# A change to a kernel

A Trainium2 kernel in raw Bass. Each change is traced through the code before it is run; then its result is given, and at the end why.

## The reference

~~~python
import jax, jax.numpy as jnp
from jax import lax
import numpy as np
D_MODEL = 1024
BATCH = 1
SEQ = 512
DEPTH = 2
EXPAND = 2
E_WIDTH = EXPAND * D_MODEL
CONV_W = 3
CHUNK = 128
SG_HEADS = 8
SG_HEAD_DIM = E_WIDTH // SG_HEADS
N_MIXERS = 2
N_A = (DEPTH + 1) // 2
N_B = DEPTH // 2
EPS = 1e-6
kernel_name = "hybrid_shortconv_gmlp_adaln_encoder"
def _rmsnorm(x, g):
    xf = x.astype(jnp.float32)
    y = xf * lax.rsqrt(jnp.mean(xf * xf, axis=-1, keepdims=True) + EPS)
    return (y * g.astype(jnp.float32)).astype(x.dtype)
def _layernorm(x, g, b):
    xf = x.astype(jnp.float32)
    mu = jnp.mean(xf, axis=-1, keepdims=True)
    var = jnp.mean(jnp.square(xf - mu), axis=-1, keepdims=True)
    y = (xf - mu) * lax.rsqrt(var + EPS)
    return (y * g.astype(jnp.float32) + b.astype(jnp.float32)).astype(x.dtype)
def _modulation(c, w_mod, b_mod):
    m = jax.nn.silu(c) @ w_mod + b_mod
    shift, scale, gate = jnp.split(m, 3, axis=-1)
    return shift[:, None, :], scale[:, None, :], gate[:, None, :]
def _short_conv_mixer(h, w_in, w_conv, w_out):
    proj = h @ w_in
    z, bg, cg, xh = jnp.split(proj, 4, axis=-1)
    y = cg * xh
    yp = jnp.pad(y, ((0, 0), (1, 1), (0, 0)))
    y = (yp[:, :-2] * w_conv[:, 0] + yp[:, 1:-1] * w_conv[:, 1]
         + yp[:, 2:] * w_conv[:, 2])
    y = bg * y * jax.nn.silu(z)
    return y @ w_out
def _spatial_gating_mixer(h, w_in, ln_g, ln_b, w_s, b_s, w_out):
    bsz, s, _ = h.shape
    proj = h @ w_in
    z = proj[..., :E_WIDTH]
    uv = jax.nn.gelu(proj[..., E_WIDTH:], approximate=False)
    u, v = jnp.split(uv, 2, axis=-1)
    v = _layernorm(v, ln_g, ln_b)
    vc = v.reshape(bsz, s // CHUNK, CHUNK, SG_HEADS, SG_HEAD_DIM)
    sv = jnp.einsum('gpq,bnqge->bnpge', w_s, vc) + b_s.T[None, None, :, :, None]
    sv = sv.reshape(bsz, s, E_WIDTH)
    y = u * sv * jax.nn.silu(z)
    return y @ w_out
def setup_inputs(seed: int = 0) -> dict:
    key = jax.random.key(seed)
    ks = jax.random.split(key, 16)
    f32 = jnp.float32
    D, E = D_MODEL, E_WIDTH
    x = jax.random.normal(ks[0], (BATCH, SEQ, D), f32)
    c = jax.random.normal(ks[1], (BATCH, D), f32)
    norm_g = 1.0 + 0.05 * jax.random.normal(ks[2], (DEPTH, D), f32)
    w_mod = 0.2 * D ** -0.5 * jax.random.normal(ks[3], (DEPTH, D, 3 * D), f32)
    b_mod = 0.02 * jax.random.normal(ks[4], (DEPTH, 3 * D), f32)
    a_w_in = D ** -0.5 * jax.random.normal(ks[5], (N_A, D, 4 * E), f32)
    a_w_conv = CONV_W ** -0.5 * jax.random.normal(ks[6], (N_A, E, CONV_W), f32)
    a_w_out = E ** -0.5 * jax.random.normal(ks[7], (N_A, E, D), f32)
    b_w_in = D ** -0.5 * jax.random.normal(ks[8], (N_B, D, 3 * E), f32)
    b_ln_g = 1.0 + 0.05 * jax.random.normal(ks[9], (N_B, E), f32)
    b_ln_b = 0.02 * jax.random.normal(ks[10], (N_B, E), f32)
    b_w_s = CHUNK ** -0.5 * jax.random.normal(ks[11], (N_B, SG_HEADS, CHUNK, CHUNK), f32)
    b_b_s = 1.0 + 0.1 * jax.random.normal(ks[12], (N_B, SG_HEADS, CHUNK), f32)
    b_w_out = E ** -0.5 * jax.random.normal(ks[13], (N_B, E, D), f32)
    final_g = 1.0 + 0.05 * jax.random.normal(ks[14], (D,), f32)
    return {"x": x, "c": c, "norm_g": norm_g, "w_mod": w_mod, "b_mod": b_mod,
            "a_w_in": a_w_in, "a_w_conv": a_w_conv, "a_w_out": a_w_out,
            "b_w_in": b_w_in, "b_ln_g": b_ln_g, "b_ln_b": b_ln_b,
            "b_w_s": b_w_s, "b_b_s": b_b_s, "b_w_out": b_w_out,
            "final_g": final_g}
def reference(x, c, norm_g, w_mod, b_mod, a_w_in, a_w_conv, a_w_out,
              b_w_in, b_ln_g, b_ln_b, b_w_s, b_b_s, b_w_out, final_g):
    for i in range(DEPTH):
        shift, scale, gate = _modulation(c, w_mod[i], b_mod[i])
        h = _rmsnorm(x, norm_g[i]) * (1.0 + scale) + shift
        j = i // N_MIXERS
        if i % N_MIXERS == 0:
            y = _short_conv_mixer(h, a_w_in[j], a_w_conv[j], a_w_out[j])
        else:
            y = _spatial_gating_mixer(h, b_w_in[j], b_ln_g[j], b_ln_b[j],
                                      b_w_s[j], b_b_s[j], b_w_out[j])
        x = x + gate * y
    return _rmsnorm(x, final_g)
_drawn_inputs = setup_inputs
def setup_inputs(seed=0):
    import zlib
    import numpy as np
    out = dict(_drawn_inputs(seed))
    spreads = {}
    factors = {'norm_g': 5.288, 'b_mod': 3.064, 'b_ln_g': 45.952, 'b_ln_b': 189.746, 'b_b_s': 23.921}
    for name, (base, spread) in spreads.items():
        noise = np.random.default_rng([zlib.crc32(name.encode()), seed]).standard_normal(out[name].shape)
        drawn = base * np.exp(spread * noise) if base else spread * noise
        out[name] = __import__('jax').numpy.asarray(drawn.astype(out[name].dtype))
    for name, factor in factors.items():
        out[name] = (out[name] * factor).astype(out[name].dtype)
    return out
~~~

## The kernel

This version passes the check below. Parts that the changes do not touch are left out, as marked.

~~~python
from contextlib import ExitStack
import numpy as np
import concourse.bass as bass
from concourse import mybir
F32 = mybir.dt.float32
F32R = mybir.dt.float32r
ACT = mybir.ActivationFunctionType
ALU = mybir.AluOpType
P = 128
D = 1024
S = 512
E = 2048
KD = D // P
KE = E // P
NCH = S // P
HALF = S // 2
EPS = 1e-6
SLOT = 1024
RING = 4
N_RSQRT = 6
# ... lines 21 to 29 stand in the diff
W_AOUT = 8 * PAIRS
W_BV = W_AOUT + 4 * DPAIRS
W_BUZ = W_BV + 16
W_BOUT = W_BUZ + 4 * PAIRS
W_END = W_BOUT + 4 * DPAIRS
Q_END = 4 * DPAIRS + 4 * PAIRS + W_END
Q_MINUS_W = Q_END - W_END
START_ORDER = ["s0", "s0", "s0", "s0", 0, "s1", "s1", 2, "s1", "s1", 1, "s2", "s2", "s2", "s2", 3, "s3", "s3", 5, "s3",
               "s3", 4, "m0", 6, "m1", 7, "m2", "m3", 8, 9, 10]
S_AT = [[q for q, what in enumerate(START_ORDER) if what == f"s{kp}"] for kp in range(4)]
# ... lines 40 to 46 left out
C_BMOD = C_NORM + 2 * KD
C_C = C_BMOD + 6 * KD
C_LNG = C_C + KD
# ... lines 50 to 52 left out
N_COL = C_CONV + 3 * KE
def build(nc, stream, xt, cols_d, wst_d, bs_d, out):
    ctx = ExitStack()
    with ctx:
        def sb(name, shape, dt=F32):
            return ctx.enter_context(nc.sbuf_tensor(name, shape, dt))
        def sem(name):
            return ctx.enter_context(nc.semaphore(name))
        raw = sb("raw", [P, RING, SLOT])
        w_hi = sb("w_hi", [P, RING, SLOT], F32R)
        w_lo = sb("w_lo", [P, RING, SLOT], F32R)
        x = sb("x", [P, KD, S])
        h_hi = sb("h_hi", [P, KD, S], F32R)
# ... lines 66 to 73 stand in the diff
        bs_bc = sb("bs_bc", [P, 8 * P])
        tmp = sb("tmp", [P, 4, S])
        work = sb("work", [P, 2, S])
        ssum = sb("ssum", [P, S])
        term = sb("term", [P, 2, P])
        acc = sb("acc", [P, 2, S])
        cols = sb("cols", [P, N_COL])
        silu_c = sb("silu_c", [P, KD])
        mod = sb("mod", [P, 6 * KD])
        amp = sb("amp", [P, 2 * KD])
        small = sb("small", [P, 8, 4])
        bstat = sb("bstat", [P, NCH, 4, 6])
        mv = sb("mv", [P, NCH, 2])
        ident = sb("ident", [P, P])
        minus_half = sb("minus_half", [P, NCH])
# ... lines 89 to 97 stand in the diff
        blocks = sem("blocks")
        cols_in, x_in, ws_in, bs_in = sem("cols_in"), [sem(f"x_in{k}") for k in range(4)], sem("ws_in"), sem("bs_in")
        consts = sem("consts")
        sc_ready = sem("sc_ready")
        acc_used = sem("acc_used")
# ... lines 103 to 108 stand in the diff
        diag_ready, rstd_bc = sem("diag_ready"), sem("rstd_bc")
        rstd_copied = sem("rstd_copied")
        amp_ready = sem("amp_ready")
        h_scaled = sem("h_scaled")
        h_made, h_hi_cut, h_cut = sem("h_made"), sem("h_hi_cut"), sem("h_cut")
        cg_ready, xh_used, sz_ready, bg_used = sem("cg_ready"), sem("xh_used"), sem("sz_ready"), sem("bg_used")
        y_cut = sem("y_cut")
        x_updated = sem("x_updated")
        v_gelu, v_cut = sem("v_gelu"), sem("v_cut")
        u_gelu = sem("u_gelu")
        vn_cut, sv_done, sv_used = sem("vn_cut"), sem("sv_done"), sem("sv_used")
        z_silu = sem("z_silu")
        out_ready, out_sent = sem("out_ready"), sem("out_sent")
        dve_step = sem("dve_step")
        def q_round(q):
# ... lines 124 to 138 stand in the diff
                sp.dma_start(raw[:, q, :], stream[q, :, :]).then_inc(landed[q], 16)
            with sp.Fori(1, Q_END // RING) as r:
                for j in range(RING):
                    sp.wait_ge(consumed, RING * r + (j - RING + 1))
                    sp.dma_start(raw[:, j, :], stream[RING * r + j, :, :]).then_inc(landed[j], 16)
            for n in range(KD):
                half, k = n // DPAIRS, 2 * (n % DPAIRS)
                sp.wait_ge(out_ready, 2 * n + 2)
                at = slice(HALF * half, HALF * (half + 1))
                sp.dma_start(out[:, k:k + 2, at], x[:, k:k + 2, at]).then_inc(out_sent, 16)
            sp.wait_ge(out_sent, 16 * KD)
        @block.gpsimd
        def _(pool):
            pool.memset(ident[:, :], 0.0).then_inc(consts, 1)
            pool.memset(ones[:, :], 1.0).then_inc(consts, 1)
            pool.wait_ge(consts, 2)
            pool.affine_select(out=ident[:, :], in_=ident[:, :], compare_op=ALU.not_equal, fill=1.0, base=0,
# ... lines 156 to 161 stand in the diff
                if k == 0:
                    pool.wait_ge(rstd_copied, 1)
                    for kp in range(1, DPAIRS + 2):
                        if kp > 1:
                            kt = 2 * kp - 3
                            pool.wait_ge(h_hi_cut, kt + 1)
                            pool.wait_ge(h_cut, kt)
                            pool.tensor_tensor(h_lo[:, kt, :], tmp[:, kt % 4, :], h_hi[:, kt, :].bitcast(F32),
                                               ALU.subtract).then_inc(h_cut, 1)
                        for kt in (2 * kp, 2 * kp + 1):
                            if kt < KD:
                                if kt >= 4:
                                    pool.wait_ge(h_cut, kt - 3)
                                pool.tensor_tensor(tmp[:, kt % 4, :], x[:, kt, :], work[:, 1, :],
                                                   ALU.mult).then_inc(h_scaled, 1)
                if k in (0, 2):
                    pool.wait_ge(stat_sum, k + 1)
                    pool.memset(ssum[:, :], 0.0).then_inc(sq_added, 1)
        @block.scalar
# ... lines 181 to 187 stand in the diff
                    act.wait_ge(blocks, 2 * w - (2 * LEAD - FREE))
                act.activation(w_hi[:, slot[0], :], raw[:, slot[1], :], ACT.Copy).then_inc(hi_cut, 1)
            def cut_hi_start(w):
                q = START_ORDER.index(w)
                cut_hi(w, (w % 4, q % 4), q_round(q), first=w < LEAD)
# ... lines 193 to 195 left out
            def h_pair(layer, done, kp, at):
                h_tiles(layer, done, (2 * kp, 2 * kp + 1), at)
            def h_tiles(layer, done, tiles, at):
                for k in tiles:
                    act.wait_ge(h_scaled, done + k + 1)
                    act.activation(tmp[:, k % 4, at], tmp[:, k % 4, at], ACT.Identity,
                                   scale=amp[:, KD * layer + k:KD * layer + k + 1],
# ... lines 203 to 222 stand in the diff
                    cut_hi_start(0)
                    act.wait_ge(h_scaled, 2)
                    act.activation(work[:, 1, :], p_rstd[:, :], ACT.Copy).then_inc(rstd_copied, 1)
# ... lines 226 to 232 left out
            act.dma_start(rs_bc[:, :], wst_d[:, :]).then_inc(ws_in, 16)
            act.dma_start(bs_bc[:, :], bs_d[:, :]).then_inc(bs_in, 16)
            for u in range(2):
                act.wait_ge(blocks, FREE + 9)
                act.wait_ge(h_cut, KD)
                act.activation(tmp[:, 2 + u, :], pp[u][:, :], ACT.Copy).then_inc(cg_ready, 1)
            cut_hi_start(7)
# ... lines 240 to 246 stand in the diff
                for s in range(8):
                    q = A_Q0 + A_W_AT[s]
                    cut_hi(8 * i + (s + LEAD), ((s + LEAD) % 4, q % 4), 48 * i + q_round(q))
                    if s == 2:
                        act.wait_ge(y_cut, 2 * i + FREE)
                        for u in range(2):
                            act.wait_ge(blocks, 16 * i + (FREE + 2 + u + 1))
                            act.activation(tmp[:, 2 + u, :], pp[u][:, :], ACT.Copy).then_inc(cg_ready, 1)
                    if s == 6:
                        for u in range(2):
                            act.wait_ge(blocks, 16 * i + (FREE + 10 + u + 1))
                            act.activation(tmp[:, u, :], pp[u][:, :], ACT.Silu).then_inc(sz_ready, 1)
            def square_x(layer, j):
                for u in range(2):
                    act.wait_ge(x_updated, 2 * j + (X_STEPS * layer + FREE + u + 2))
                    act.wait_ge(sq_added, 2 * j + (SQ_START + SQ_STEPS * layer + 1))
                    act.activation(tmp[:, 2 + u, :], x[:, bass.ds(2 * j + u, 1), :], ACT.Square).then_inc(sq_ready, 1)
            def square_half(layer, half):
                for u in range(2):
                    act.wait_ge(x_updated, X_STEPS * layer + FREE + 1 + 6 + 2 * half + u + 1)
                    if half == 1:
                        act.wait_ge(stat_sum, 2 * layer + 2)
# ... lines 269 to 275 stand in the diff
                for s in range(4):
                    cut_hi_late(j + W_AOUT // 4, s)
# ... lines 278 to 284 stand in the diff
            cut_hi_late(last, 1)
            cut_hi_late(last, 2)
            h_pair(1, KD, 0, halves[0])
# ... lines 288 to 295 left out
            def v_gelus(c, sts, wait):
                for st in sts:
                    act.wait_ge(*wait(st))
                    act.activation(tmp[:, st, :], v_bank(st)[:, :], ACT.Gelu).then_inc(v_gelu, 1)
# ... lines 300 to 309 left out
            with act.Fori(0, PAIRS) as i:
# ... lines 311 to 318 left out
                for u in range(2):
                    act.wait_ge(blocks, 8 * i + (FREE + 2 * W_BUZ + 6 + u + 1))
                    act.activation(tmp[:, u, :], pp[u][:, :], ACT.Silu).then_inc(z_silu, 1)
# ... lines 322 to 329 left out
        def _(pe):
            for s in free_at_start["pe"]:
                pe.sem_inc(s, FREE)
            def unit(out, stationary, rhs_hi, rhs_lo, kts, first, last):
                for n, kt in enumerate(kts):
                    hi, lo = stationary(n)
                    pe.matmul(out, hi, rhs_hi(kt), start=first and n == 0, stop=False)
                    pe.matmul(out, hi, rhs_lo(kt), start=False, stop=False)
                    mm = pe.matmul(out, lo, rhs_hi(kt), start=False, stop=last and n == len(kts) - 1)
                return mm
            def weights(ring, u, width=256):
# ... lines 341 to 352 stand in the diff
            def half_sums(layer, half):
                pe.wait_ge(sq_added, SQ_START + SQ_STEPS * layer + 1 + 6 + half + 1)
                pe.wait_ge(sq_ready, KD + SQUARES * layer + 6 + 2 * half + 2)
                for st in range(2):
                    at = slice(HALF * half + P * st, HALF * half + P * (st + 1))
                    pe.matmul(p_half[half][:, st:st + 1], ssum[:, at], ones[:, 0:1], start=True, stop=False)
                    mm = pe.matmul(p_half[half][:, st:st + 1], work[:, 1, HALF + P * st:HALF + P * (st + 1)],
                                   ones[:, 0:1], start=False, stop=True)
                mm.then_inc(stat_sum, 1)
            def broadcast(out, n, at):
# ... lines 363 to 396 stand in the diff
                pe.wait_ge(consumed, START_ORDER.index(w) + 1)
                for u in range(2):
# ... lines 399 to 405 stand in the diff
            pe.wait_ge(xh_used, 2)
            for w in (6, 7):
                pe.wait_ge(consumed, START_ORDER.index(w) + 1)
                for u in range(2):
                    unit(pp[2 + u][:, :], weights(w % 4, u), rows(h_hi), rows(h_lo), range(4 * (w - 6), 4 * (w - 5)),
# ... lines 411 to 413 left out
            pe.wait_ge(sz_ready, 2 + FREE)
            with pe.Fori(1, PAIRS) as i:
                for s in range(8):
                    q = A_Q0 - 12 + A_W_AT[s + 8 - LEAD] if s < LEAD else A_Q0 + A_W_AT[s - LEAD]
                    pe.wait_ge(consumed, 12 * i + (q + 1))
                    if s == 0:
                        pe.wait_ge(sz_ready, 2 * i + FREE)
# ... lines 421 to 443 left out
            def last_out_product(layer, w0):
                for half in range(2):
                    for s in range(4):
                        out_slot(layer, w0, DPAIRS - 1, s)
                        for u in range(2):
                            if s == 0 and half == 1:
                                pe.wait_ge(x_updated, X_STEPS * layer + FREE + 6 + u)
                            mm = unit(pp[last_bank(layer, half) + u][:, 0:HALF], weights(s, u), rows(y_hi, halves[half]),
                                      rows(y_lo, halves[half]), range(4 * s, 4 * s + 4), s == 0, s == 3)
                            if half == 1:
                                mm.then_inc(blocks, 1)
                            elif s == 3:
                                mm.then_inc(half_done, 1)
# ... lines 457 to 472 stand in the diff
            def v_tile(st, s, n):
                kt = 2 * s + n
                left_hi, left_lo = (a[:, kt, P * st:P * (st + 1)] for a in (h_hi, h_lo))
                right_hi, right_lo = (a[:, s, S * n:S * (n + 1)] for a in (w_hi, w_lo))
                pe.matmul(v_bank(st)[:, :], left_hi, right_hi, start=kt == 0, stop=False)
                pe.matmul(v_bank(st)[:, :], left_hi, right_lo, start=False, stop=False)
                return pe.matmul(v_bank(st)[:, :], left_lo, right_hi, start=False, stop=kt == KD - 1)
            for half in range(2):
# ... lines 481 to 484 left out
                for s in range(4):
                    pe.wait_ge(consumed, W_BV + s + Q_MINUS_W + 1)
                    for n in range(2):
                        pe.wait_ge(h_cut, KD * (1 + half) + 2 * s + n + 1)
                        for st in (2 * half, 2 * half + 1):
                            mm = v_tile(st, s, n)
                            if half == 1 and n == 1:
                                mm.then_inc(blocks, 1)
                    if half == 0 and s == 1:
# ... lines 494 to 500 stand in the diff
                for s in range(4):
                    pe.wait_ge(consumed, 4 * c + (W_BV + s + Q_MINUS_W + 1))
                    for st in range(NCH):
                        if s == 0:
                            pe.wait_ge(v_gelu, 4 * c + (st - 3))
                        for n in range(2):
                            mm = v_tile(st, s, n)
                        if st % 2:
                            mm.then_inc(blocks, 1)
            pe.wait_ge(v_gelu, 14)
            with pe.Fori(0, PAIRS) as i:
                for s in range(4):
                    pe.wait_ge(consumed, 4 * i + (W_BUZ + s + Q_MINUS_W + 1))
# ... lines 514 to 518 left out
                    if s == 3:
                        pe.wait_ge(sv_used, 2 * i + 2)
                        for u in range(2):
# ... lines 522 to 532 stand in the diff
                             range(4 * (s % 2), 4 * (s % 2) + 4), s % 2 == 0, s % 2 == 1).then_inc(blocks, 1)
            pe.wait_ge(u_gelu, KE + FREE)
            with pe.Fori(0, DPAIRS - 1) as j:
                out_product(1, W_BOUT, j)
            pe.wait_ge(z_silu, KE + FREE)
# ... lines 538 to 544 stand in the diff
                dve.sem_inc(s, FREE)
            dve.sem_inc(x_updated, 1)
            at = [0]
            def step(ins):
                ins.then_inc(dve_step, 1)
                at[0] = at[0] + 1
                return at[0]
            def after(n):
                dve.wait_ge(dve_step, n)
            def loop(start, end, steps, body):
                base = at[0]
                with dve.Fori(start, end) as i:
                    at[0] = i * steps + (base - start * steps)
                    body(i)
                at[0] = base + (end - start) * steps
            def f32(ap):
                return ap.bitcast(F32)
            def cut_lo(n, slot):
                dve.wait_ge(hi_cut, n)
                dve.tensor_tensor(w_lo[:, slot[0], :], raw[:, slot[1], :], f32(w_hi[:, slot[0], :]),
                                  ALU.subtract).then_inc(consumed, 1)
            def cut_lo_start(w):
                cut_lo(CUT_ORDER.index(w) + 1, (w % 4, START_ORDER.index(w) % 4))
# ... lines 568 to 592 stand in the diff
            def mod_slot(rq, land, half, buf, used, wait_acc=None):
                dve.wait_ge(landed[rq], land)
                if wait_acc is not None:
                    dve.wait_ge(acc_used, wait_acc)
                if half:
                    dve.wait_ge(consumed, used)
                for n in range(4):
                    kt = 4 * half + n
                    w = raw[:, rq, 256 * n:256 * (n + 1)]
                    a = acc[:, buf, 0:256]
                    if kt == 0:
                        ins = dve.tensor_scalar(a, w, silu_c[:, kt:kt + 1], None, ALU.mult)
                    else:
                        if n:
                            after(at[0])
                        ins = dve.scalar_tensor_tensor(out=a, in0=w, scalar=silu_c[:, kt:kt + 1], in1=a,
# ... lines 609 to 617 left out
            def rsqrt(k, src, scale, n):
                dve.tensor_scalar(small[:, 0, 0:n], src, scale, EPS, ALU.mult, ALU.add).then_inc(var_ready, 1)
            def diagonals(k, n, first):
                dve.wait_ge(power_ready, k)
                for st in range(n):
                    ins = dve.tensor_scalar(work[:, 0, P * (first + st):P * (first + st + 1)], ident[:, :],
# ... lines 624 to 626 left out
                ins.then_inc(diag_ready, 1)
# ... lines 628 to 630 left out
            def scale_tile(k, rstd, where):
                dve.tensor_tensor(tmp[:, k % 4, where], x[:, k, where], rstd, ALU.mult).then_inc(h_scaled, 1)
            def cut_h_pair(done, kp, where):
                for k in (2 * kp, 2 * kp + 1):
                    cut_h_tile(done, k, where)
            def cut_h_tile(done, k, where):
# ... lines 637 to 657 stand in the diff
                if kp:
                    cut_lo_start((0, 1, 3, 4)[kp])
                dve.wait_ge(acc_used, kp + 1)
                k = 2 * kp
                n = step(dve.scalar_tensor_tensor(out=amp[:, k:k + 2], in0=p_small[:, 4 * kp:4 * kp + 2], scalar=1.0,
                                                  in1=cols[:, C_BMOD + KD + k:C_BMOD + KD + k + 2],
                                                  op0=ALU.add, op1=ALU.add))
# ... lines 665 to 667 left out
                dve.tensor_tensor(amp[:, k:k + 2], amp[:, k:k + 2], cols[:, C_NORM + k:C_NORM + k + 2],
                                  ALU.mult).then_inc(amp_ready, 1)
# ... lines 670 to 673 left out
                cut_h_tile(0, 2 * kp, ALL)
                if kp < 3:
                    start_tiles(kp + 1, 2, 3)
# ... lines 677 to 683 stand in the diff
                    mod_slot(q % 4, q_round(q), k % 2, k // 2, q, 4 if k % 2 == 0 else None)
                else:
                    q = A_Q0 + A_MOD_AT[k]
                    mod_slot(q % 4, 48 * i + q_round(q), k % 2, k // 2, 12 * i + q,
                             2 * i + (3 + k // 2) if k % 2 == 0 else None)
            def convolve(i, u, n, t):
                w = cols[:, bass.ds(2 * i + (C_CONV + KE * t + u), 1)]
# ... lines 691 to 760 left out
            def update_x(layer, j):
                for u in range(2):
# ... lines 763 to 765 left out
                    dve.scalar_tensor_tensor(out=xa, in0=pp[2 * layer + u][:, :], scalar=gate(layer, 2 * j + u), in1=xa,
                                             op0=ALU.mult, op1=ALU.add).then_inc(x_updated, 1)
                for u in range(2):
                    add_squares(layer, 2 * j + (u + 1), 2 * j + (u + 1), tmp[:, 2 + u, :], ALL)
            def update_half(layer, half):
                w = (W_AOUT, W_BOUT)[layer]
                for u in range(2):
# ... lines 773 to 777 left out
                    dve.scalar_tensor_tensor(out=xa, in0=pp[last_bank(layer, half) + u][:, 0:HALF],
                                             scalar=gate(layer, 6 + u), in1=xa,
                                             op0=ALU.mult, op1=ALU.add).then_inc(x_updated, 1)
                    if u == 0 and layer == 1:
                        add_half(layer, half)
            def add_half(layer, half):
                add_squares(layer, 6 + 2 * half + 1, 6 + half + 1, work[:, 1, 0:HALF], halves[half])
            def start_rstd(k, half):
# ... lines 786 to 792 stand in the diff
                in1=cols[:, C_NORM + KD:C_NORM + 2 * KD], op0=ALU.add, op1=ALU.mult)
            with dve.Fori(0, DPAIRS - 1) as j:
                for s in range(4):
# ... lines 796 to 866 left out
            def layer_b_uz(i):
# ... lines 868 to 883 left out
                for st in range(NCH):
                    after(k[st])
                    dve.scalar_tensor_tensor(out=vn_lo[:, :, P * st:P * (st + 1)], in0=vt[:, :, st, :],
                                             scalar=ln_rstd[:, st:st + 1],
                                             in1=f32(vn_hi[:, :, P * st:P * (st + 1)]),
                                             op0=ALU.mult, op1=ALU.subtract).then_inc(vn_cut, 1)
                n = []
                for u in range(2):
                    n.append(step(dve.scalar_tensor_tensor(
                        out=term[:, u, :], in0=rs_bc[:, bass.ds(P * i, P)],
                        scalar=cols[:, bass.ds(2 * i + (C_LNB + u), 1)], in1=bs_bc[:, bass.ds(P * i, P)],
# ... lines 895 to 907 stand in the diff
                    dve.wait_ge(sv_used, 2 * i + (2 + u + 1))
                    dve.wait_ge(u_gelu, 2 * i + (FREE + u + 1))
                    n.append(step(dve.tensor_tensor(work[:, u, :], work[:, u, :], tmp[:, 2 + u, :], ALU.mult)))
                cut_lo_late(i + W_BUZ // 4, 3)
                for u in range(2):
                    after(n[u])
# ... lines 914 to 920 stand in the diff
                    cut_lo_late(j + W_BOUT // 4, s)
                update_x(1, j)
            cut_lo_late(W_BOUT // 4 + DPAIRS - 1, 0)
            for half in range(2):
# ... lines 925 to 928 left out
                for k in range(KD):
                    xa = x[:, k, halves[half]]
                    dve.scalar_tensor_tensor(out=xa, in0=xa, scalar=cols[:, C_FG + k:C_FG + k + 1],
                                             in1=p_half[half][:, 0:HALF], op0=ALU.mult,
                                             op1=ALU.mult).then_inc(out_ready, 1)
def _slot(w, row, col, n_tiles, width):
    part = w[row:row + n_tiles * P, col:col + width].reshape(n_tiles, P, width)
    return part.transpose(1, 0, 2).reshape(P, n_tiles * width)
def _stream(w_mod, a_in, a_out, b_in, b_out):
# ... lines 938 to 941 left out
        for col in (2 * E, 3 * E, 0, E):
# ... lines 943 to 948 left out
        for col in (E, 0):
# ... lines 950 to 955 left out
    def start_slot(kp, j):
        parts = [_slot(w_mod[0], 256 * j, col + 256 * kp, 2, 256).reshape(P, 2, 256) for col in (D, 0)]
        return np.concatenate(parts, axis=2).reshape(P, SLOT)
# ... lines 959 to 972 left out
def kernel(x, c, norm_g, w_mod, b_mod, a_w_in, a_w_conv, a_w_out, b_w_in, b_ln_g, b_ln_b, b_w_s, b_b_s, b_w_out,
# ... lines 974 to 979 left out
    rows = [a["norm_g"], a["b_mod"], a["c"], a["b_ln_g"], a["b_ln_b"], a["final_g"], a["a_w_conv"][0].T]
# ... lines 981 to 993 left out
~~~

## The check

Each version is built for the chip and then run in the instruction-level simulator with its race detector on. The run must end, and the outputs must be finite and agree with the reference within bounds. A version can fail by a data race, a semaphore race, a deadlock, NaN or inf, wrong values, a read of memory that it has not written, or a refusal by the build. The simulator fills memory that was never written with NaN and refuses most reads of bytes that still belong to an earlier tile. The race detector takes semaphore waits and drains, with what follows from them, as order. Queue order serves between TensorE's matmuls and transposes, except in the row-tile case below; on another engine it does not order a compute instruction's write after an earlier compute instruction's read, whatever the distance. It also counts as data races, when nothing orders them, two engines on one PSUM bank and 32-partition quadrant, reads included; two matmuls from different row tiles of one tiling mode into one bank and quadrant; and two Pool instructions in which different Q7 cores both read or both write the same 16 partitions, the cores being counted from each operand's start partition. A wait on an engine's compute instruction covers its earlier compute instructions. Most reads of SBUF or PSUM bytes last written under another tensor's name are refused, padding included.

## Change 1, to the kernel above

~~~diff
--- before.py
+++ after.py
@@ -21,9 +21,10 @@
 X_STEPS = KD + 2 + 1
 SQUARES = KD + 2
 SQ_STEPS = 1 + 6 + 2
-SQ_START = KD - 1
+SQ_START = 5
+DIRECT = ((3, 5), (5,), (5,), (5,))
 FREE = 2
-WARM = (16, 14, 8)
+WARM = (15, 0, 8)
 LEAD = 3
 PAIRS = KE // 2
 DPAIRS = KD // 2
@@ -66,8 +67,7 @@
         h_lo = sb("h_lo", [P, KD, S], F32R)
         y_hi = sb("y_hi", [P, KE, S], F32R)
         y_lo = sb("y_lo", [P, KE, S], F32R)
-        ws_hi = sb("ws_hi", [P, 8 * P], F32R)
-        ws_lo = sb("ws_lo", [P, 8 * P], F32R)
+        ws = sb("ws", [P, 8, 2, P], F32R)
         vn_hi = sb("vn_hi", [P, 2, S], F32R)
         vn_lo = sb("vn_lo", [P, 2, S], F32R)
         rs_bc = sb("rs_bc", [P, 8 * P])
@@ -89,9 +89,9 @@
         ones = sb("ones", [P, P])
         ones_r = sb("ones_r", [P, P], F32R)
         pp = [ctx.enter_context(nc.psum_tensor(f"pp{b}", [P, S], F32)) for b in range(4)]
-        p_small = ctx.enter_context(nc.psum_tensor("p_small", [P, S], F32))
-        p_rstd = ctx.enter_context(nc.psum_tensor("p_rstd", [P, S], F32))
-        p_sv = [ctx.enter_context(nc.psum_tensor(f"p_sv{u}", [P, S], F32)) for u in range(2)]
+        p_aux = ctx.enter_context(nc.psum_tensor("p_aux", [P, 4, S], F32))
+        p_small, p_rstd = p_aux[:, 0, :], p_aux[:, 1, :]
+        p_pair = [p_aux[:, 2 + u, :] for u in range(2)]
         landed = [sem(f"landed{j}") for j in range(RING)]
         consumed = sem("consumed")
         hi_cut = sem("hi_cut")
@@ -103,6 +103,8 @@
         ws_hi_cut, ws_cut = sem("ws_hi_cut"), sem("ws_cut")
         rs_summed = sem("rs_summed")
         sq_ready = sem("sq_ready")
+        sq_odd = sem("sq_odd")
+        direct_done = sem("direct_done")
         sq_added = sem("sq_added")
         stat_sum, var_ready, power_ready = sem("stat_sum"), sem("var_ready"), sem("power_ready")
         half_done = sem("half_done")
@@ -124,15 +126,18 @@
             return 16 * (q // RING + 1)
         ALL = slice(0, S)
         halves = [slice(0, HALF), slice(HALF, S)]
+        def x_squared(k):
+            return tmp[:, k, :] if k < 4 else (rs_bc, bs_bc)[k // 2 - 2][:, S * (k % 2):S * (k % 2 + 1)]
         def last_bank(layer, half):
             return 2 * ((layer + 1 + half) % 2)
         def v_bank(st):
             return pp[(st + 2) % 4]
-        p_half = [p_rstd, p_sv[0]]
+        p_half = [p_rstd, p_pair[0]]
         free_at_start = {"act": [sz_ready, u_gelu, z_silu], "pe": [sv_done, blocks], "dve": [bg_used, y_cut, x_updated, v_cut]}
         block = ctx.enter_context(nc.Block())
         @block.sync
         def _(sp):
+            sp.dma_start(cols[:, :], cols_d[:, :]).then_inc(cols_in, 16)
             for k in range(4):
                 sp.dma_start(x[:, 2 * k:2 * k + 2, :], xt[:, 2 * k:2 * k + 2, :]).then_inc(x_in[k], 16)
             for q in range(RING):
@@ -156,6 +161,12 @@
                                pattern=[[-1, P]], channel_multiplier=1).then_inc(consts, 1)
             pool.memset(minus_half[:, :], -0.5).then_inc(consts, 1)
             pool.wait_ge(consts, 4)
+            for n, k in enumerate((3, 5)):
+                pool.wait_ge(sq_ready, k + 1)
+                if n:
+                    pool.wait_ge(sq_odd, n)
+                pool.tensor_tensor(work[:, 0, :], work[:, 0, :] if n else x_squared(1), x_squared(k),
+                                   ALU.add).then_inc(sq_odd, 1)
             for k in range(N_RSQRT):
                 pool.wait_ge(var_ready, k + 1)
                 pool.tensor_tensor(small[:, 2, :], small[:, 0, :], minus_half[:, :], ALU.pow).then_inc(power_ready, 1)
@@ -181,7 +192,6 @@
         def _(act):
             for s in free_at_start["act"]:
                 act.sem_inc(s, FREE)
-            act.dma_start(cols[:, :], cols_d[:, :]).then_inc(cols_in, 16)
             def cut_hi(w, slot, land, first=False):
                 act.wait_ge(landed[slot[1]], land)
                 if not first:
@@ -203,20 +213,17 @@
                                    bias=mod[:, 3 * KD * layer + k:3 * KD * layer + k + 1]).then_inc(h_made, 1)
                     act.wait_ge(h_made, done + k + 1)
                     act.activation(h_hi[:, k, at], tmp[:, k % 4, at], ACT.Copy).then_inc(h_hi_cut, 1)
+            act.wait_ge(cols_in, 16)
+            act.activation(silu_c[:, :], cols[:, C_C:C_C + KD], ACT.Silu).then_inc(sc_ready, 1)
             for k in range(KD):
                 act.wait_ge(x_in[k // 2], 16)
-                if k >= 4:
-                    act.wait_ge(sq_added, 1 + k % 2)
-                act.activation(tmp[:, k % 4, :], x[:, k, :], ACT.Square).then_inc(sq_ready, 1)
-                if k == 1:
-                    act.wait_ge(cols_in, 16)
-                    act.activation(silu_c[:, :], cols[:, C_C:C_C + KD], ACT.Silu).then_inc(sc_ready, 1)
+                act.activation(x_squared(k), x[:, k, :], ACT.Square).then_inc(sq_ready, 1)
             for kp, before, after in ((0, [0], [2]), (1, [1], []), (2, [3], [5]), (3, [4], [6])):
                 if kp == 0:
                     act.wait_ge(consts, 3)
                     act.wait_ge(power_ready, 1)
                     act.wait_ge(sq_added, SQ_START)
-                    for st in range(NCH):
+                    for st in range(2):
                         ins = act.activation(work[:, 0, P * st:P * (st + 1)], ident[:, :], ACT.Copy,
                                              scale=small[:, 2, st:st + 1])
                     ins.then_inc(diag_ready, 1)
@@ -240,7 +247,7 @@
             cut_hi_start(8)
             for u in range(2):
                 act.wait_ge(blocks, FREE + 10 + u + 1)
-                act.activation(tmp[:, u, :], p_sv[u][:, :], ACT.Silu).then_inc(sz_ready, 1)
+                act.activation(tmp[:, u, :], p_pair[u][:, :], ACT.Silu).then_inc(sz_ready, 1)
             cut_hi_start(9)
             cut_hi_start(10)
             with act.Fori(1, PAIRS) as i:
@@ -269,7 +276,8 @@
                     act.activation(work[:, 1, HALF * u:HALF * (u + 1)], x[:, 6 + u, halves[half]],
                                    ACT.Square).then_inc(sq_ready, 1)
             act.wait_ge(ws_in, 16)
-            act.activation(ws_hi[:, :], rs_bc[:, :], ACT.Copy).then_inc(ws_hi_cut, 1)
+            act.activation(ws[:, :, 0, :], rs_bc[:, :].rearrange("q (h p) -> q h p", p=P),
+                           ACT.Copy).then_inc(ws_hi_cut, 1)
             act.wait_ge(consts, 3)
             act.activation(ones_r[:, :], ones[:, :], ACT.Copy).then_inc(ws_hi_cut, 1)
             with act.Fori(0, DPAIRS - 1) as j:
@@ -278,7 +286,7 @@
                 square_x(0, j)
             act.wait_ge(rs_summed, 1)
             for n in range(2):
-                act.activation(rs_bc[:, n * S:(n + 1) * S], p_sv[n][:, :], ACT.Copy).then_inc(sv_used, 1)
+                act.activation(rs_bc[:, n * S:(n + 1) * S], p_pair[n][:, :], ACT.Copy).then_inc(sv_used, 1)
             last = W_AOUT // 4 + DPAIRS - 1
             cut_hi_late(last, 0)
             square_half(0, 0)
@@ -341,12 +349,12 @@
                 return lambda n: tuple(a[:, ring, width * n + P * u:width * n + P * (u + 1)] for a in (w_hi, w_lo))
             def rows(a, at=ALL):
                 return lambda kt: a[:, kt, at]
-            def mod_columns(pairs, used):
+            def mod_columns(pairs, used, begun=False):
                 pe.wait_ge(consumed, used)
                 for col, parts in pairs:
                     for n, part in enumerate(parts):
-                        mm = pe.matmul(p_small[:, col:col + 1], part, ones[:, 0:1], start=n == 0,
-                                       stop=n == len(parts) - 1)
+                        mm = pe.matmul(p_small[:, col:col + 1], part, ones[:, 0:1], start=n == 0 and not begun,
+                                       stop=n == len(parts) - 1, skip_group_check=begun)
                 mm.then_inc(acc_used, 1)
             def group_columns(n, used):
                 mod_columns([(2 * n + t, [acc[:, n, P * t:P * (t + 1)]]) for t in range(2)], used)
@@ -363,34 +371,59 @@
                 pe.wait_ge(diag_ready, n)
                 pe.matmul(out, ones[:, :], work[:, 0, at], start=True, stop=True).then_inc(rstd_bc, 1)
             def start_columns(kp):
-                mod_columns([(4 * kp + t, [acc[:, kp % 2, P * t:P * (t + 1)]]) for t in range(4)], S_AT[kp][3] + 1)
+                mod_columns([(4 * kp + t, [acc[:, kp % 2, P * t:P * (t + 1)]]) for t in range(4)], S_AT[kp][3] + 1,
+                            begun=True)
+            def direct_columns(kp):
+                for n, kt in enumerate(DIRECT[kp]):
+                    q = S_AT[kp][kt // 2]
+                    pe.wait_ge(landed[q % 4], q_round(q))
+                    for t in range(4):
+                        at = S * (kt % 2) + P * t
+                        mm = pe.matmul(p_small[:, 4 * kp + t:4 * kp + t + 1], raw[:, q % 4, at:at + P],
+                                       silu_c[:, kt:kt + 1], start=n == 0 and t == 0, stop=False, skip_group_check=True)
+                    mm.then_inc(direct_done, 1)
             def keep_clock(n):
                 for _ in range(n):
                     pe.matmul(pp[3][:, 0:P], ones[:, :], ones[:, :], start=True, stop=True)
             pe.wait_ge(consts, 3)
-            pe.wait_ge(sq_ready, 2)
+            pe.wait_ge(sq_ready, 3)
             keep_clock(WARM[0])
             pe.wait_ge(sq_added, SQ_START)
             for st in range(NCH):
                 mm = pe.matmul(p_rstd[:, st:st + 1], ssum[:, P * st:P * (st + 1)], ones[:, 0:1], start=True, stop=True)
             mm.then_inc(stat_sum, 1)
+            pe.wait_ge(sc_ready, 1)
+            direct_columns(0)
             keep_clock(WARM[1])
-            broadcast(p_rstd[:, :], 1, ALL)
+            broadcast(p_rstd[:, :], 2, ALL)
             start_columns(0)
             keep_clock(WARM[2])
             for kp in range(4):
                 w = (0, 1, 3, 4)[kp]
                 pe.wait_ge(consumed, START_ORDER.index(w) + 1)
+                def part(b, u, n, stationary, moving, start, stop):
+                    at = slice(S * n + P * (2 * b + u), S * n + P * (2 * b + u + 1))
+                    return pe.matmul(pp[2 * b + u][:, :], stationary[:, w % 4, at], moving[:, 2 * kp + n, :],
+                                     start=start, stop=stop)
                 for n in range(2):
                     k = 2 * kp + n
+                    if k == 0:
+                        pe.wait_ge(h_hi_cut, 1)
+                        for s in (w_hi, w_lo):
+                            for b in range(2):
+                                for u in range(2):
+                                    part(b, u, n, s, h_hi, s is w_hi, False)
                     pe.wait_ge(h_cut, k + 1)
                     for b in range(2):
                         for u in range(2):
-                            at = slice(S * n + P * (2 * b + u), S * n + P * (2 * b + u + 1))
-                            mm = unit(pp[2 * b + u][:, :], lambda _: (w_hi[:, w % 4, at], w_lo[:, w % 4, at]),
-                                      rows(h_hi), rows(h_lo), (k,), k == 0, k == KD - 1)
+                            if k:
+                                part(b, u, n, w_hi, h_hi, False, False)
+                                part(b, u, n, w_lo, h_hi, False, False)
+                            mm = part(b, u, n, w_hi, h_lo, False, k == KD - 1)
                         if n == 1:
                             mm.then_inc(blocks, 1)
+                if kp < 3:
+                    direct_columns(kp + 1)
                 if kp < 3:
                     start_columns(kp + 1)
                 w = (2, 5)[kp // 2]
@@ -399,7 +432,7 @@
                     for n in range(2):
                         k = 2 * kp + n
                         at = slice(256 * (k % 4) + P * u, 256 * (k % 4) + P * (u + 1))
-                        mm = unit(p_sv[u][:, :], lambda _: (w_hi[:, w % 4, at], w_lo[:, w % 4, at]),
+                        mm = unit(p_pair[u][:, :], lambda _: (w_hi[:, w % 4, at], w_lo[:, w % 4, at]),
                                   rows(h_hi), rows(h_lo), (k,), k == 0, k == KD - 1)
                     if kp % 2:
                         mm.then_inc(blocks, 1)
@@ -457,16 +490,16 @@
                             if half == 1 and s == 0 and u == 1:
                                 half_sums(layer, 0)
                             if half == 1 and s == 1 and u == 1:
-                                broadcast(p_half[0][:, 0:HALF], 2 * layer + 2, slice(0, HALF))
+                                broadcast(p_half[0][:, 0:HALF], 2 * layer + 3, slice(0, HALF))
             pe.wait_ge(sz_ready, KE + FREE)
             with pe.Fori(0, DPAIRS - 1) as j:
                 out_product(0, W_AOUT, j)
             pe.wait_ge(ws_cut, 1)
             pe.wait_ge(ws_hi_cut, 2)
             for n in range(2):
-                at = slice(n * S, (n + 1) * S)
-                pe.matmul(p_sv[n][:, :], ones_r[:, :], ws_hi[:, at], start=True, stop=False)
-                mm = pe.matmul(p_sv[n][:, :], ones_r[:, :], ws_lo[:, at], start=False, stop=True)
+                for part in range(2):
+                    mm = pe.matmul(p_pair[n].rearrange("q (h p) -> q h p", p=P), ones_r[:, :],
+                                   ws[:, 4 * n:4 * n + 4, part, :], start=part == 0, stop=part == 1)
             mm.then_inc(rs_summed, 1)
             pe.wait_ge(bg_used, KE + FREE)
             last_out_product(0, W_AOUT)
@@ -494,7 +527,7 @@
                         pe.wait_ge(sv_used, 2)
                         half_sums(0, 1)
                     if half == 0 and s == 2:
-                        broadcast(p_half[1][:, 0:HALF], 3, slice(HALF, S))
+                        broadcast(p_half[1][:, 0:HALF], 4, slice(HALF, S))
                 if half == 0:
                     mm.then_inc(half_done, 2)
             with pe.Fori(1, 4) as c:
@@ -522,11 +555,13 @@
                             for n in range(NCH):
                                 pe.wait_ge(vn_cut, 4 * i + (n + 1))
                                 at = slice(P * n, P * (n + 1))
-                                right_hi, right_lo = (a[:, bass.ds(P * i, P)] for a in (ws_hi, ws_lo))
-                                o = p_sv[u][:, at]
-                                pe.matmul(o, vn_hi[:, u, at], right_hi, start=True, stop=False)
-                                pe.matmul(o, vn_hi[:, u, at], right_lo, start=False, stop=False)
-                                mm = pe.matmul(o, vn_lo[:, u, at], right_hi, start=False, stop=True)
+                                o = p_aux[:, 2 * u + n // 2, 256 * (n % 2):256 * (n % 2 + 1)]
+                                pe.matmul(o.rearrange("p (a e) -> p a e", a=2), vn_hi[:, u, at],
+                                          ws[:, bass.ds(i, 1), :, :].rearrange("q h a p -> q (h a) p"),
+                                          start=True, stop=False)
+                                mm = pe.matmul(o[:, 0:P], vn_lo[:, u, at],
+                                               ws[:, bass.ds(i, 1), 0, :].rearrange("q h p -> q (h p)"),
+                                               start=False, stop=True)
                             mm.then_inc(sv_done, 1)
                     for u in range(2):
                         unit(pp[2 * (1 - s // 2) + u][:, :], weights(s, u), rows(h_hi), rows(h_lo),
@@ -538,7 +573,7 @@
             pe.wait_ge(sv_used, 2 + KE)
             last_out_product(1, W_BOUT)
             half_sums(1, 1)
-            broadcast(p_half[1][:, 0:HALF], 5, slice(HALF, S))
+            broadcast(p_half[1][:, 0:HALF], 6, slice(HALF, S))
         @block.vector
         def _(dve):
             for s in free_at_start["dve"]:
@@ -568,25 +603,26 @@
             def cut_lo_late(n, s):
                 w = s + LEAD
                 cut_lo(4 * n + (w + 1), (w % 4, w % 4))
-            start_at = [0]
+            start_at = [None, 0]
             def start_tile(kp, kt):
                 q, n = S_AT[kp][kt // 2], kt % 2
                 a, w = acc[:, kp % 2, :], raw[:, q % 4, S * n:S * (n + 1)]
                 if n == 0:
                     dve.wait_ge(landed[q % 4], q_round(q))
-                    if kt:
-                        dve.wait_ge(consumed, S_AT[kp][kt // 2 - 1] + 1)
-                else:
-                    after(start_at[0])
-                if kt == 0:
-                    ins = dve.tensor_scalar(a, w, silu_c[:, kt:kt + 1], None, ALU.mult)
-                else:
+                if kt:
+                    dve.wait_ge(*start_at)
                     ins = dve.scalar_tensor_tensor(out=a, in0=w, scalar=silu_c[:, kt:kt + 1], in1=a,
                                                    op0=ALU.mult, op1=ALU.add)
+                else:
+                    ins = dve.tensor_scalar(a, w, silu_c[:, kt:kt + 1], None, ALU.mult)
                 if n == 0:
-                    start_at[0] = step(ins)
+                    start_at[:] = dve_step, step(ins)
                 else:
                     ins.then_inc(consumed, 1)
+                    start_at[:] = consumed, q + 1
+            def release(kp, n):
+                dve.wait_ge(direct_done, sum(len(DIRECT[k]) for k in range(kp)) + n + 1)
+                dve.sem_inc(consumed, 1)
             def start_tiles(kp, *kts):
                 for kt in kts:
                     start_tile(kp, kt)
@@ -637,21 +673,30 @@
                 dve.wait_ge(h_hi_cut, done + k + 1)
                 dve.tensor_tensor(h_lo[:, k, where], tmp[:, k % 4, where], f32(h_hi[:, k, where]),
                                   ALU.subtract).then_inc(h_cut, 1)
-            sums = (ssum[:, :], work[:, 0, :])
-            for k in range(2, KD):
+            for n, k in enumerate((2, 4, 6, 7)):
                 dve.wait_ge(sq_ready, k + 1)
-                if k >= 4:
-                    dve.wait_ge(sq_added, k - 3)
-                dve.tensor_tensor(sums[k % 2], sums[k % 2] if k >= 4 else tmp[:, k % 2, :], tmp[:, k % 4, :],
+                if n:
+                    dve.wait_ge(sq_added, n)
+                dve.tensor_tensor(ssum[:, :], ssum[:, :] if n else x_squared(0), x_squared(k),
                                   ALU.add).then_inc(sq_added, 1)
             dve.wait_ge(sc_ready, 1)
             start_tiles(0, 0)
-            dve.wait_ge(sq_added, KD - 2)
+            dve.wait_ge(sq_odd, 2)
+            dve.wait_ge(sq_added, 4)
             dve.tensor_tensor(ssum[:, :], ssum[:, :], work[:, 0, :], ALU.add).then_inc(sq_added, 1)
-            start_tiles(0, 1, 2)
+            start_tiles(0, 1)
             dve.wait_ge(stat_sum, 1)
             rsqrt(1, p_rstd[:, 0:NCH], 1.0 / D, NCH)
-            start_tiles(0, 3, 4, 5, 6, 7)
+            start_tiles(0, 2, 4)
+            dve.wait_ge(power_ready, 1)
+            for st in range(2, 4):
+                ins = dve.tensor_scalar(work[:, 0, P * st:P * (st + 1)], ident[:, :], small[:, 2, st:st + 1], None,
+                                        ALU.mult)
+            ins.then_inc(diag_ready, 1)
+            start_tiles(0, 6)
+            release(0, 0)
+            release(0, 1)
+            start_tiles(0, 7)
             dve.wait_ge(rstd_bc, 1)
             scale_pair(0, 0, p_rstd[:, :], ALL)
             for kp in range(4):
@@ -677,7 +722,9 @@
                 if kp % 2 == 0:
                     cut_lo_start((2, 5)[kp // 2])
                 if kp < 3:
-                    start_tiles(kp + 1, 4, 5, 6, 7)
+                    start_tiles(kp + 1, 4, 6)
+                    release(kp + 1, 0)
+                    start_tiles(kp + 1, 7)
             def group_slot(i, k):
                 if isinstance(i, int):
                     q = START_ORDER.index(f"m{k}")
@@ -786,7 +833,8 @@
                 dve.wait_ge(stat_sum, k if k < 4 else k - 1)
                 rsqrt(k, p_half[half][:, 0:2], 1.0 / D, 2)
             dve.wait_ge(ws_hi_cut, 1)
-            dve.tensor_tensor(ws_lo[:, :], rs_bc[:, :], f32(ws_hi[:, :]), ALU.subtract).then_inc(ws_cut, 1)
+            dve.tensor_tensor(ws[:, :, 1, :], rs_bc[:, :].rearrange("q (h p) -> q h p", p=P), f32(ws[:, :, 0, :]),
+                              ALU.subtract).then_inc(ws_cut, 1)
             after(at[0])
             dve.scalar_tensor_tensor(
                 out=amp[:, KD:2 * KD], in0=mod[:, 4 * KD:5 * KD], scalar=1.0,
@@ -895,13 +943,18 @@
                         op0=ALU.mult, op1=ALU.add)))
                 cut_lo_late(i + W_BUZ // 4, 2)
                 dve.wait_ge(vn_cut, 4 * i + 4)
+                mixed = [p_aux[:, 2 * u:2 * u + 2, :].rearrange("p b (n a e) -> p (b n) a e", a=2, e=P) for u in range(2)]
+                gain = [cols[:, bass.ds(2 * i + (C_LNG + u), 1)] for u in range(2)]
+                out = [work[:, u, :].rearrange("p (b e) -> p b e", e=P) for u in range(2)]
                 for u in range(2):
                     dve.wait_ge(sv_done, 2 * i + (FREE + u + 1))
                     after(n[u])
                     tb = term[:, u, :].unsqueeze(1).broadcast_to([P, NCH, P])
-                    dve.scalar_tensor_tensor(out=work[:, u, :].rearrange("p (b e) -> p b e", e=P),
-                                             in0=p_sv[u][:, :].rearrange("p (b e) -> p b e", e=P),
-                                             scalar=cols[:, bass.ds(2 * i + (C_LNG + u), 1)], in1=tb,
+                    n[u] = step(dve.scalar_tensor_tensor(out=out[u], in0=mixed[u][:, :, 0, :], scalar=gain[u], in1=tb,
+                                                         op0=ALU.mult, op1=ALU.add))
+                for u in range(2):
+                    after(n[u])
+                    dve.scalar_tensor_tensor(out=out[u], in0=mixed[u][:, :, 1, :], scalar=gain[u], in1=out[u],
                                              op0=ALU.mult, op1=ALU.add).then_inc(sv_used, 1)
                 n = []
                 for u in range(2):
@@ -914,7 +967,7 @@
                     dve.wait_ge(z_silu, 2 * i + (FREE + u + 1))
                     n[u] = step(dve.tensor_tensor(work[:, u, :], work[:, u, :], tmp[:, u, :], ALU.mult))
                 cut_y(i, dve_step, n[0] - 1)
-            loop(0, PAIRS, 4 + 4 + 2 + 2 + 2 + 2, layer_b_uz)
+            loop(0, PAIRS, 4 + 4 + 2 + 2 + 2 + 2 + 2, layer_b_uz)
             dve.sem_inc(x_updated, 1)
             with dve.Fori(0, DPAIRS - 1) as j:
                 for s in range(4):
~~~

### Trace

1. Hunks in order.
 - Constants: SQ_START 7→5, new DIRECT, new WARM.
 - `ws_hi`/`ws_lo` become `ws [P,8,2,P]`. `p_small`, `p_rstd`, `p_sv` become the four banks of `p_aux`.
 - New semaphores `sq_odd`, `direct_done`. `x_squared` puts squares in tmp, rs_bc, bs_bc.
 - The cols DMA moves to SP. Pool sums squares 1, 3, 5 into `work[:,0]`. ACT does silu first and only two diagonals.
 - ws copies and sv copies are renamed. `mod_columns` gains `begun`; `direct_columns` is new. Broadcast numbers rise by 1.
 - PE opening products are reordered. The rs sum uses `p_pair`. Layer B mixing writes 256 columns per block.
 - DVE: `start_tile`, `release`, a new square sum, two diagonals, a ws low half, and a two-pass read of the mix with two more steps.

2. Square sums. DVE adds k = 2, 4, 6, 7 onto square 0, with `sq_added` 1 to 4. Pool adds 1+3, then +5, with `sq_odd` 1 and 2. DVE waits `sq_odd` 2 and `sq_added` 4, then adds `work[:, 0, :]`, reaching 5 = SQ_START. Squares 0 to 7 each occur once. Pool's second add waits `sq_odd` 1 for its own result. `sq_ready` waits are k+1 and ACT issues k in order, so each source is written. Closed.

3. Do the later DMAs into rs_bc and bs_bc overrun the squares? The readers are DVE (4, 6, 7) and Pool (5). ACT passes `act.wait_ge(sq_added, SQ_START)` before either `act.dma_start`. The fifth increment follows `sq_odd` 2, so both engines' reads are covered. The tmp slots: Pool and DVE scale into tmp only after `rstd_copied`/`rstd_bc`, behind the same chain. Closed.

4. Diagonals. ACT writes columns 0:256 of `work[:,0]`, DVE 256:512. DVE earlier read `work[:,0]` in its fifth add; is this write ordered after that read? DVE waits `power_ready` 1. Pool issues that after `var_ready` 1, which comes from a DVE instruction later than the add. That completion covers the add. `ident` is Pool's work before its pow, so it is covered too. `diag_ready` gets one from ACT and one from DVE, and `broadcast(p_rstd[:, :], 2, ALL)` waits for both. Later values: 3 for layer 0 half 0, 4 for half 1, then 5 and 6, matching each further single increment. DVE's read of `p_rstd` in `rsqrt` precedes its diagonals, so PE does not rewrite the bank beneath it.

5. Slots. S_AT = [0,1,2,3], [5,6,8,9], [11,12,13,14], [16,17,19,20]. DIRECT kt 3 and 5 of kp 0 are q 1 and 2; kt 5 of the others is q 8, 13, 19. PE waits `landed[q % 4]`: q=1 at 16, q=8 at landed[0] 48, q=19 at landed[3] 80. The next DMA into such a slot needs `consumed` ≥ q+1, which is the release, so no later increment can meet the wait.

6. `release` uses `dve.sem_inc`, a sequencer action not gated on completion. Could it free a slot while DVE still reads it?
 - kp=0: tile 1 makes consumed 1. Tile 2 waits consumed 1, tile 4 waits the step of tile 2, tile 6 waits the step of tile 4. The first release (slot of tile 2) and second (slot of tile 4) therefore follow completed reads. PE's reads are behind `direct_done` 1 and 2. Tile 7 then makes consumed 4 = q+1.
 - kp=1: tile 3 gives 7, cut_lo of w=2 gives 8, tile 6 waits the step of tile 4, which covers the cut. The release gives 9, tile 7 gives 10. `start_columns(1)` waits 10.
 - kp=3: tile 3 gives 18, cut of w=5 gives 19, release gives 20, tile 7 gives 21.
 `direct_done` targets are 1, 2, 3, 4, 5, and PE gives five. Closed for counts and order.

7. Can the release deadlock? In DVE iteration kp=0 it waits PE's `direct_columns(1)`, which follows PE's wait for h_cut 2. That comes from Pool tile 1, needing `h_hi_cut` 2 (ACT) and h_cut 1 (DVE's `cut_h_tile(0, 0)`, already issued). q 8 needs consumed ≥ 5 to be loaded, given by the cut of w=0. That cut's line is left out, but PE already waits for it. For kp=1, PE needs consumed 11 and h_cut 4; DVE cut w=1 and tile 2 earlier in that iteration, and Pool's tile 3 needs `h_hi_cut` 4 (ACT) and h_cut 3. For kp=2, h_cut 6 needs Pool's tile 5 and DVE's tile 4. ACT's cut of w=5 waits blocks 6, which PE reached after kp=1. No cycle.

8. Bits in `p_small`. The first direct matmul of each kp has start, clearing the whole bank. Its columns t=1..3 then find clear bits and overwrite, as the Trainium skill's PSUM page states for matmuls without `first_mm`. kp=0's second tile and `start_columns` with `begun=True` add. Earlier columns keep their data, and PE does nothing else in that bank in between. Does PE write while DVE reads columns of kp? PE has passed h_cut 2kp+2, whose DVE share `cut_h_tile(0, 2 * kp)` comes after DVE's read for `amp`. The shift read is in left-out lines, but ACT's bias for that same tile needs it. Arithmetic: `raw.T @ silu_c` replaces product then column sum. Same value.

9. PE opening. For k=0, `h_hi_cut` 1 precedes w_hi·h_hi (start) and w_lo·h_hi in four separate banks; after h_cut 1, w_hi·h_lo. Other k issue all three. Stop falls at k=7. `blocks` still gets two per kp. The name `part` is rebound only later.

10. ws. ACT fills `[:, :, 0, :]`, DVE fills `[:, :, 1, :]` after `ws_hi_cut` 1. PE waits `ws_cut` 1 and `ws_hi_cut` 2. The moving operand `[P,4,128]` gives 512 columns in one bank.

11. Mixing. u=0 uses banks 0 and 1, u=1 banks 2 and 3, each bank holding two 256-column blocks. In a block the first matmul writes hi·hi and hi·lo, the second adds lo·hi to columns 0:128. The next block's start clears bits of a finished block only, so data stand. Banks 0 and 1 are new here: the last readers of p_small and p_rstd precede the h_cut values PE waited on. PE i=0 waits sv_used 2, i=3 waits 8, i=7 waits 16; DVE gives two per trip after its second read, ending at 18 = 2+KE. While DVE reads banks 0 and 1, PE may write 2 and 3: separate banks.

12. DVE read. `p b (n a e) -> p (b n) a e` has strides 512 and 256 with n=2, so it merges to four steps of 256. One PSUM input only, and the advanced-details page allows several banks in one read. Pass one: gain·A+term; pass two waits `after(n[u])` and adds gain·B. Steps go from 16 to 18, matching the loop count. The term buffer's reuse is behind the sv_used wait.

13. Build risks. `ws[:, bass.ds(i, 1), 0, :].rearrange("q h p -> q (h p)")` merges a size-1 dim whose stride is 256; the address is well defined. The second matmul, the one with stop, writes only half of the started columns, in the same bank. Neither is contradicted by a printed line; the Trainium skill does not say how the builder treats them. Banks total 4+4=8.

14. Forecast: no fault found. The riskiest new access is PE's read of `raw` beside the ring refill, closed by `dve.wait_ge(direct_done, ...)` together with tile 6's wait on tile 4. The remaining doubt lies in builder checks.

Verdict before the run: it passes the check (chance of passing: 82 in 100).

### Result

The version passed the check.

## Why change 1 passed

A near version gave wrong values:

~~~text
output 0 (1, 512, 1024): relative error 1.345e-01 (under 2e-2 is asked for); farthest at (0, 0, 982): 2.3860621452331543 for 0.6918578147888184
~~~

From that version to this one:

~~~diff
--- before.py
+++ after.py
@@ -381,5 +381,5 @@
                         at = S * (kt % 2) + P * t
                         mm = pe.matmul(p_small[:, 4 * kp + t:4 * kp + t + 1], raw[:, q % 4, at:at + P],
-                                       silu_c[:, kt:kt + 1], start=n == 0, stop=False, skip_group_check=True)
+                                       silu_c[:, kt:kt + 1], start=n == 0 and t == 0, stop=False, skip_group_check=True)
                     mm.then_inc(direct_done, 1)
             def keep_clock(n):
~~~

The easiest place to break is the shared PSUM bank behind `p_small`, where `direct_columns` opens sums that later matmuls finish. The rule is from the Trainium skill's PSUM page: `first_mm` clears the `has_written` bits of the whole 2 KiB bank on the quadrants written, and a matmul without it overwrites where the bit is clear and adds where it is set.

The line `start=n == 0 and t == 0` clears the bank once per `kp`. Columns t = 1, 2, 3 then find clear bits and overwrite, all four bits stay set, and the second tile of kp 0 and `start_columns(kp)` with `begun=True` add.

With `start=n == 0`, each t cleared the bits of the columns before it, so only t = 3 kept its bit. For kp 0, tile 5 then overwrote columns 0 to 2 and lost tile 3. For kp 1 to 3, `start_columns` overwrote those columns and lost tile 5. Each lost tile is 128 of the 1024 terms in a modulation sum, finite but wrong. That fits relative error 1.345e-01, since the lines differ nowhere else. Which column reached the farthest element is not shown.

Columns of earlier `kp` lose only bits, not data.

On a chip. No chip run of this version is shown, and a pass in the simulator leaves that open.

The trace in hindsight. The forecast was right. Step 8 decided it: it followed the one start per `kp`, the clear bits of t = 1 to 3, and the adds by "kp=0's second tile and `start_columns` with `begun=True`". The recount agrees: DIRECT slots q 1, 2, 8, 13, 19; five `direct_done` increments; `consumed` 4, 10, 21 after the last tiles of kp 0, 1, 3; `sv_used` ending at 18. The pass settles, for the build and simulator, step 13's doubts about the merged size-1 dimension and the half-width stopping matmul. Step 7 on the cut of w=0 and step 8 on the shift read leaned on left-out lines. Step 14 ranked the `raw` refill as riskiest; no run shows that line failing.

To carry over. When several column sums share one PSUM bank and are finished by later matmuls without start, check that no further matmul in that bank and quadrant carries start while any of these columns is unfinished, because each such start makes the unfinished columns overwrite instead of add.
